# A change to a kernel

A Trainium2 kernel in raw Bass. Each change is traced through the code before it is run; then its result is given, and at the end why.

## The inputs

From the reference program:

~~~python
D_MODEL = 1024
BATCH = 1
SEQ = 512
DEPTH = 1
N_META = 16
BLOCK = 128
META_PAD = BLOCK - N_META
HEAD_DIM = 64
SB_HEADS = (D_MODEL // 2) // HEAD_DIM
RWKV_HEADS = (D_MODEL // 2) // HEAD_DIM
SB_WIDTH = SB_HEADS * HEAD_DIM
RWKV_WIDTH = RWKV_HEADS * HEAD_DIM
MIX_WIDTH = SB_WIDTH + RWKV_WIDTH
D_FF = 2816
W_LORA = 32
A_LORA = 32
G_LORA = 96
N_RWKV_COLS = 3 * RWKV_WIDTH + W_LORA + A_LORA + G_LORA
IN_COLS = 3 * SB_WIDTH + N_RWKV_COLS
RMS_EPS = 1e-6
LNX_EPS = 64e-5
GRID_W = 64
A_HEADS = 4
B_HEADS = 8
NA_ROWS_MAX = 8
NA_COLS = 16
C_HEADS = 8
C_KV_HEADS = 2
WINDOW = 128
T5_BUCKETS = 32
T5_MAX_DIST = 128
N_BRANCH = 3
BRANCH_W = 512
A_COLS = 3 * A_HEADS * 2 * HEAD_DIM
B_COLS = 3 * B_HEADS * HEAD_DIM
C_COLS = (C_HEADS + 2 * C_KV_HEADS) * HEAD_DIM
IN_COLS_2 = A_COLS + B_COLS + C_COLS
EPS = 1e-6
NEG = -1e30
_drawn_inputs = setup_inputs
def setup_inputs(seed=0):
    out = dict(first_inputs(seed))
    for name, value in second_inputs(seed + 1).items():
        if name != "x":
            out[name + "_2"] = value
    return out
def setup_inputs(seed=0):
    import zlib
    import numpy as np
    out = dict(_drawn_inputs(seed))
    spreads = {}
    factors = {'ffn1_norm': 4.651,
     'mix_norm': 2.909,
     'rwkv_w_up': 3.522,
     'rwkv_k_k': 20.167,
     'rwkv_k_a': 2.77,
     'rwkv_lnx_w': 21.291,
     'rwkv_lnx_b': 21.362,
     'ffn2_norm': 6.824,
     'lambda_q2_2': 4.614,
     'lambda_k2_2': 175.288,
     'subln_gain_2': 2.885,
     'sink_logits_2': 66.333,
     'norm_ffn2_2': 3.049}
    for name, (base, spread) in spreads.items():
        noise = np.random.default_rng([zlib.crc32(name.encode()), seed]).standard_normal(out[name].shape)
        drawn = base * np.exp(spread * noise) if base else spread * noise
        out[name] = __import__('jax').numpy.asarray(drawn.astype(out[name].dtype))
    for name, factor in factors.items():
        out[name] = (out[name] * factor).astype(out[name].dtype)
    return out
~~~

## The kernel

This version passes the check below. Parts that the changes do not touch are left out, as marked.

~~~python
import itertools
import math
from contextlib import ExitStack
import numpy as np
import concourse.bass as bass
from concourse import mybir
F32 = mybir.dt.float32
F32R = mybir.dt.float32r
ALU = mybir.AluOpType
ACT = mybir.ActivationFunctionType
AX = mybir.AxisListType
D = 1024
DT = D // 128
NM, SEQ = 16, 512
L = NM + SEQ
HALF = L // 2
DFF = 2816
FT = DFF // 128
HD = 64
# ... lines 20 to 23 left out
CH = 64
# ... lines 25 to 28 left out
NR, NSPLIT = 4, 3
SLOT = 1024
NREL = L + SEQ - 1
FRONT = CH - NM
LP = FRONT + L
VECS = {}
def _vec_columns():
    at = 0
# ... lines 37 to 42 left out
        at += n
    return at
# ... lines 45 to 51 stand in the diff
    + [f"level_{b}" for b in LEVELS])}
C_RESET = C_CHUNK + 64 * len(CHUNK)
NCONST = C_RESET + L
def shape_constants():
    c = np.zeros((128, NCONST), np.float32)
    p, f = np.arange(128)[:, None], np.arange(128)[None, :]
    def put(name, m):
        c[:, CONSTS[name]:CONSTS[name] + 128] = m
# ... lines 60 to 65 stand in the diff
    put("sb_mask", np.where(f == 127, -NEG, np.where(f < p, 0.0, NEG)))
    def put_chunk(name, m):
        c[:, CHUNK[name]:CHUNK[name] + CH] = m
    s, t = p % CH, np.arange(CH)[None, :]
# ... lines 70 to 122 left out
SEMAPHORES = (
    ["load", "cst", "eps", "small", "gate_up", "rows", "stored"]
    + [f"x{k}" for k in range(DT)] + [f"w_in{i}" for i in range(NR)]
    + ["w_hi", "w_lo", "w_used",
# ... lines 127 to 130 left out
       "kn", "lora", "sig", "asig", "ksq", "lw", "ran", "dec", "dinv", "knorm", "am", "kp", "rk", "rkb", "kroot",
       "ends", "chi", "rho", "bonus", "guard", "rec", "kk", "kappa", "kap", "beta",
       "cleared", "scored", "nb", "xc", "fscored", "turned", "bcv", "t1", "tu", "xv", "vh",
# ... lines 134 to 145 stand in the diff
           "g_scaled": ("nb", 9), "g_prod": ("xc", 9), "g_sum": ("t1", 9), "m_lo": ("rs", 9),
           "qk2": ("qk", 8), "v_out2": ("v_out", 5)}
class Waits:
    def __init__(self, engine, sems):
        self.engine, self.sems, self.passed = engine, sems, {}
    def wait_ge(self, name, value):
        if value > self.passed.get(name, 0):
            self.passed[name] = value
            self.engine.wait_ge(self.sems[name], value + GOES_ON.get(name, ("", 0))[1])
def taken_in_turn(takes, slots):
    at = {}
    for i, (name, _) in enumerate(takes):
        at[name] = (i % slots, takes[i - slots][1] if i >= slots else ("load", 0))
    return at
ROOTS = [2, 4, 5, 6, 8, 10, 11, 12]
# ... lines 161 to 165 left out
def mixer_units():
    units = [("a", h, i) for h in range(4) for i in range(4)]
    for p in range(4):
        units += [("b", p, g) for g in range(4)]
        if p == 0:
            units.append(("root", 0, 0))
# ... lines 172 to 182 stand in the diff
    def event(name, *keys):
        made[name] = made.get(name, 0) + 1
        for key in keys:
            count[name, key] = made[name]
    for u, step in mixer_order(units, "PE"):
        kind, h, i = u
        heads = kind in ("a", "b", "c")
        if step == "scores" and kind == "a":
            event("a_z", (u, 0))
        if step == "scores" and heads:
            event("a_z", (u, 1))
        if step == "turn" and kind != "root":
# ... lines 195 to 202 stand in the diff
        if step == "pt" and heads:
            event("a_pt")
            event("a_pt", u)
        if step == "pt" and kind == "fin":
            event("yh", h)
        if step == "exp" and heads:
            event("a_exp", (u, 0))
            event("a_exp", (u, 1))
            if kind == "c":
                event("a_sexp", u)
        if step == "square" and kind == "a":
            event("a_sq", u)
        if step == "yh" and kind in ("b", "c") and i == 3:
# ... lines 216 to 222 stand in the diff
                event("a_min", (u, 0))
                event("a_min", (u, 1))
            event("a_sum", (u, 0))
            event("a_sum", (u, 1))
# ... lines 227 to 230 left out
        if step == "join" and kind in ("a", "b", "c"):
            if kind == "c":
                event("a_den", u)
# ... lines 234 to 240 stand in the diff
            event("yl", (4 if kind == "b" else 8) + h)
    return count
def build(nc, dram, out):
    ctx = ExitStack()
    with ctx:
        S = {name: ctx.enter_context(nc.semaphore("s_" + name)) for name in SEMAPHORES}
# ... lines 247 to 250 left out
        def place(name, at, *shape, dtype=F32):
            n = -(-int(np.prod(shape)) // 8) * 8
            assert at % 8 == 0 and at + n <= total_cols, (name, at, n, total_cols)
            while name in names:
                name += "_"
            names.add(name)
            t = nc.alloc_sbuf_tensor_at(name, [128, *shape], dtype, offset=base + 4 * at)
            return t[tuple(slice(None) for _ in range(len(shape) + 1))], at + n
        X, at = place("X", 0, DT, L)
        WR, at = place("WR", at, NR, SLOT)
        WH, at = place("WH", at, NSPLIT, SLOT, dtype=F32R)
        WL, at = place("WL", at, NSPLIT, SLOT, dtype=F32R)
        CST, at = place("CST", at, NCONST)
        VEC, at = place("VEC", at, NVEC)
        RT, at = place("RT", at, L)
        TMP, at = place("TMP", at, 4, L)
        SM, at = place("SM", at, 64)
        ENDS, at = place("ENDS", at, 4, 1 + SEQ // CH)
        EPSV = SM[:, 62:64]
        RCOL = SM[:, 56:61]
        AT_N = at
        NHI, at = place("NHI", at, DT, L, dtype=F32R)
        NLO, at = place("NLO", at, DT, L, dtype=F32R)
        FREE = at
        ACC, _ = place("ACC", (total_cols - L) // 8 * 8, L)
        HH, at = place("HH", FREE, FT, L, dtype=F32R)
        HL, at = place("HL", at, FT, L, dtype=F32R)
        PS = ctx.enter_context(nc.psum_tensor("PS", [128, 8, 512], F32))
        bias_rows = nc.dram_tensor("bias_rows", [2, 12, NREL], F32).ap()
        Y, KEEP = place("Y", FREE, DT, L)
        QK, at = place("QK", KEEP, 8, L)
        V, at = place("V", at, 5, 512)
        AT_RKV = at
        GAP = AT_RKV - KEEP
        CHANNELS, at = place("CHANNELS", KEEP, GAP + 12 * LP)
        RKV = CHANNELS[:, GAP:].rearrange("p (a n) -> p a n", a=12)
        WA, at = place("WA", at, L)
        XG, AFTER_XG = place("XG", at, L)
        RAW, _ = place("RAW", AFTER_XG, 2, L + 1)
        LORA, _ = place("LORA", AFTER_XG + 4 * L, 2, 512)
        KEEPS, at = place("KEEPS", AT_N, 4, 1344)
        PROD, at = place("PROD", at, 1344)
        RENEW, at = place("RENEW", at, 1344)
        assert at <= FREE
        AFTER, _ = place("AFTER", AFTER_XG, 1792)
        TURNED = [TMP.rearrange("p a n -> p (a n)")[:, 0:1792], AFTER]
        KAPPA, BETA = (CHANNELS[:, 4 * LP * i:4 * LP * (i + 1)].rearrange("p (a n) -> p a n", a=4) for i in range(2))
        LORA_G, at = place("LORA_G", KEEP + 8 * LP, 512)
        ST, at = place("ST", at, 2, 4, HD)
        assert at <= AT_RKV
        BOTH = CHANNELS[:, 0:2 * GAP].rearrange("p (w n) -> p w n", w=2)
        KROOT, _ = place("KROOT", AFTER_XG + 4 * L + 1024, HALF)
        BONUS, AFTER_BONUS = place("BONUS", AFTER_XG, 4, L)
        DEC, at = place("DEC", AT_N, 4, L)
        T, at = place("T", at, 12, L)
# ... lines 306 to 308 left out
        KAPPA_T, BETA_T = KAPPA[:, :, FRONT:LP], BETA[:, :, FRONT:LP]
        chunk_homes = []
        flat_tmp = TMP.rearrange("p a n -> p (a n)")
        def chunk_home(s, at, small):
# ... lines 313 to 316 left out
            if small is None:
                rest = []
# ... lines 319 to 321 left out
            else:
                rest = [flat_tmp[:, small + 256 * i:small + 256 * i + 256].rearrange("p (a n) -> p a n", a=4)
# ... lines 324 to 326 left out
        at = chunk_home(0, AT_N, None)
        at = chunk_home(1, at, None)
        at = chunk_home(2, at, 0)
        assert at <= FREE
        at = chunk_home(3, AFTER_BONUS, 768)
# ... lines 332 to 340 stand in the diff
        VA, at = place("VA", at, 5, 512)
        VB, at = place("VB", at, 5, 512)
        VC, AFTER_V = place("VC", at, 5, 128)
        ROWS, at = place("ROWS", AFTER_V, 2, NREL)
        HOT, at = place("HOT", at, NREL)
        TAB, at = place("TAB", at, 12)
        WIN, at = place("WIN", at, NREL)
        YL, at = place("YL", AFTER_V, 12, SEQ, dtype=F32R)
        VT, _ = place("VT", AFTER_V + 8 * SEQ - 64, 4, L)
        OA, _ = place("OA", AFTER_V + 8 * SEQ, 16, 128)
        VMB, at = place("VMB", at, 6, 128)
        STAT, at = place("STAT", at, 6, 5, 2)
        NSINK, at = place("NSINK", at, NH)
        NORMS, at = place("NORMS", at, 4, 16)
        SQUARED, at = place("SQUARED", at, 128)
# ... lines 356 to 362 stand in the diff
        assert at <= AFTER_V
        P, at = place("P", AT_N, 6, L)
        PT, at = place("PT", at, 2, 896)
        HANK, at = place("HANK", at, 2, 912)
        BIAS, at = place("BIAS", at, 3, 544)
        assert at <= FREE
        SINK = SM[:, 8:16]
        def cst(name, rows=128, cols=128):
            return CST[0:rows, CONSTS[name]:CONSTS[name] + cols]
        def vec(name, i=0, lo=0, hi=128):
            return VEC[lo:hi, VECS[name] + i:VECS[name] + i + 1]
        def pcols(pair, R, lo=0, hi=128):
# ... lines 375 to 388 left out
        U = unit_places(dram)
        scale = HD ** -0.5
        def ffn_takes(f):
            s = FFN[f][5]
            takes = []
# ... lines 394 to 399 left out
        def heads_takes(root, sem):
            first = [(("head", sem, 0), (sem, 1)), (("root", root), ("rt", ROOTS[root]))]
            return first + [(("head", sem, i), (sem, i + 1)) for i in range(1, 8)]
        def qk2_made(i):
            return ("qk2", i + 1 + min(max(i - 7, 0), 12))
        def value_takes(name, copies, sem):
            return [((name, x), (sem, copies)) for x in range(3)]
        prep_order = [("lora", 0, 0), ("lora", 0, 1), ("ss",), ("lora", 1, 0), ("lora", 1, 1), ("ksp", 0), ("lora", 2, 0),
                      ("lora", 2, 1), ("ksp", 1), ("lora", 3, 0), ("lora", 3, 1), ("ksp", 2), ("ksp", 3), ("bs", 0),
# ... lines 409 to 414 stand in the diff
        takes = []
# ... lines 416 to 425 stand in the diff
        takes += [(("head", "qk2", i), qk2_made(i)) for i in range(8, 21)]
        takes += [(("b_t", x), ("v_out2", 13)) for x in range(4)]
        takes += [(("head", "qk2", i), qk2_made(i)) for i in range(21, 26)] + value_takes("c_v", 18, "v_out2")
        takes += [(("lam",), ("lam", 3))]
        pair_of.update(taken_in_turn(takes, 4))
        takes = []
# ... lines 432 to 437 left out
            return [(("h", f, m), ("h_lo", FT * f + m + 1)) for m in range(FT)]
        def square_tmp(s):
# ... lines 440 to 446 stand in the diff
        takes += square_tmp(6) + ffn_tmp(3) + square_tmp(7)
        tmp_of = taken_in_turn(takes, 4)
# ... lines 449 to 452 left out
        units = mixer_units()
        count = mixer_counts(units)
        heads_of = [u for u in units if u[0] in ("a", "b", "c")]
        place_of = {u: k for k, u in enumerate(heads_of)}
        fin_after = {u: sum(v in place_of for v in units[:units.index(u)]) for u in units if u[0] == "fin"}
        after_fin = {u: v for v, u in zip(units, units[1:]) if v[0] == "fin"}
        def ahead(u, n):
            k = place_of[u] - n
            return heads_of[k] if k >= 0 else None
# ... lines 462 to 465 left out
        def pe_product(e, q, pair_name, parts, halves, R, done, ready=None):
# ... lines 467 to 469 left out
            for name, n in parts:
                i = U[name]
                q.wait_ge("w_lo", i + 1)
                wh, wl = WH[:, i % NSPLIT, :], WL[:, i % NSPLIT, :]
                for k in range(n):
                    if ready:
                        q.wait_ge(*ready(kt))
                    hi, lo = halves(kt)
# ... lines 478 to 522 left out
        def act_split(e, q, i):
            if i < len(plan):
                w = plan[i][1].shape[1]
                q.wait_ge(f"w_in{i % NR}", 16 * (i // NR + 1))
                q.wait_ge("w_used", i - NSPLIT + 1)
                e.activation(WH[:, i % NSPLIT, 0:w], WR[:, i % NR, 0:w], ACT.Copy).then_inc(S["w_hi"], 1)
        def dve_split(e, q, i):
            if i < len(plan):
                w = plan[i][1].shape[1]
                q.wait_ge("w_hi", i + 1)
                e.tensor_tensor(WL[:, i % NSPLIT, 0:w], WR[:, i % NR, 0:w],
                                WH[:, i % NSPLIT, 0:w].bitcast(F32), ALU.subtract).then_inc(S["w_lo"], 1)
# ... lines 535 to 734 left out
        for kind, p in ("z", 0), ("z", 1), ("t", 0), ("z", 2), ("v", 0), ("t", 1), ("z", 3), ("v", 1), ("t", 2), ("v", 2), ("t", 3), ("v", 3):
# ... lines 736 to 893 left out
                e.tensor_tensor_scan(RAN, CST[:, C_RESET:C_RESET + L], SIG, 0.0, ALU.mult, ALU.add).then_inc(S["ran"], 1)
# ... lines 895 to 1090 left out
        def four(bank, w=64):
# ... lines 1092 to 1119 left out
        def dve_rwkv(e, q):
            for c, k in mixed_order:
# ... lines 1122 to 1129 left out
                if k == 1:
# ... lines 1131 to 1137 left out
                    ident = CST[:, CHUNK["ident"]:CHUNK["ident"] + CH].unsqueeze(1).broadcast_to([128, 8, CH])
# ... lines 1139 to 1150 left out
                if k == 13:
                    q.wait_ge("ks", c + 1)
                    q.wait_ge("vh", c + 1)
                    e.tensor_tensor(RS, four(chunk_bank["ks", c][0]), VH, ALU.add).then_inc(S["rs"], 1)
                if k == 15:
                    q.wait_ge("updated", c + 1)
                    e.tensor_tensor(STT, four(chunk_bank["update", c][0]), ST[:, c % 2], ALU.add).then_inc(S["grown"], 1)
                    q.wait_ge("grown", c + 1)
                    q.wait_ge("outs", c - 1)
                    e.tensor_tensor(ST[:, 1 - c % 2], STT, ENDS[:, :, c:c + 1].broadcast_to([128, 4, HD]),
                                    ALU.mult).then_inc(S["state"], 1)
        def pool_rwkv(e, q):
            q.wait_ge("rho", 4)
            for c, k in mixed_order:
                NB, XC, TU, BCV, LT, PM, VH = chunk_homes[c % 4]
                if 3 <= k < 13 and k % 2 == 1:
                    x = (k - 3) // 2
                    q.wait_ge("nb", c + 1)
# ... lines 1169 to 1258 stand in the diff
        def row_bank(i):
            return 2 * pair_of["brow", i // 2][0] + i % 2
        grid_tiles = ([slice(0, NM)] + [slice(NM + 128 * t, NM + 128 * t + 128) for t in range(4)]
# ... lines 1262 to 1375 left out
        def probs(u, x):
            kind, h, i = u
            if kind == "a":
                return P[:, p_slot(u) + x, :]
            total = NM + 128 * blocks_of(u)
            return P[:, p_slot(u):p_slot(u) + 2, :].rearrange("p a n -> p (a n)")[:, x * total:(x + 1) * total]
        def parts_of(u, x):
            w = 128 * blocks_of(u)
            return (slice(0, w), slice(w, w + NM)) if x == 0 else (slice(NM, NM + w), slice(0, NM))
# ... lines 1385 to 1391 stand in the diff
            return NORMS[:, 0, place_of[u]:place_of[u] + 1]
        def window_of(u):
# ... lines 1394 to 1397 left out
        def halves_of_heads(p):
            return [slice(HD * x, HD * x + HD) for x in range(2)]
        def value_tile(u, x, y):
            kind, h, i = u
            if kind == "c":
                g = h // 2
                return VC[:, 1 + max(i - 1, 0) + y, HD * g:HD * g + HD]
            cols = slice(128 * h + HD * x, 128 * h + HD * x + HD)
            if i in (0, 3):
                return VB[:, 1 + (2 if i == 3 else 0) + y, cols]
            return VBO[:, i - 1 + y, cols]
        def pe_mixers(e, q):
# ... lines 1410 to 1412 left out
            for u, step in mixer_order(units, "PE"):
                kind, h, i = u
# ... lines 1415 to 1421 stand in the diff
                    if kind == "a":
                        e.transpose(PS[0:NM, 5, 384:512], P[:, slot, 0:NM], cst("ident"))
# ... lines 1424 to 1436 left out
                if step == "turn" and kind == "fin":
                    q.wait_ge("f_scl", count["f_scl", u])
                    q.wait_ge("a_pt", 2 * fin_after[u])
                    if u in after_fin:
                        q.wait_ge("yl", count["yl", after_fin[u][1]])
                    for y in range(4):
                        last = e.transpose(PS[:, 4, 128 * y:128 * y + 128], OA[:, 4 * h + y, :], cst("ident"))
                    last.then_inc(S["a_turn"], 1)
# ... lines 1445 to 1453 stand in the diff
                            last = e.matmul(o, PT[:, slot, 128 * y:128 * y + 128], VA[:, 1 + y, 128 * h:128 * h + 128],
# ... lines 1455 to 1476 stand in the diff
                        for half in range(2):
                            cols = slice(half * HALF, (half + 1) * HALF)
                            if ahead(u, 1):
                                done = "a_sum" if half else "a_min"
                                q.wait_ge(done, count[done, (ahead(u, 1), 1)])
# ... lines 1482 to 1487 left out
                    else:
                        before = ahead(u, 1 if ahead(u, 2)[0] == "a" and ahead(u, 1)[0] == "a" else 2)
                        q.wait_ge("a_sum", count["a_sum", (before, 1)])
# ... lines 1491 to 1496 left out
        def act_mixers(e, q):
            for u, step in mixer_order(units, "ACT"):
                kind, h, i = u
                heads = kind in ("a", "b", "c")
                if step == "pt" and heads:
                    slot, n = place_of[u] % 2, blocks_of(u)
# ... lines 1503 to 1515 left out
                if step == "pt" and kind == "fin":
                    q.wait_ge("a_turn", count["a_turn", u])
                    q.wait_ge("lam", 5)
                    e.activation(YH[:, h, :], PS[:, 4, :], ACT.Copy, scale=SM[:, 5:6]).then_inc(S["yh"], 1)
                if step == "exp" and heads:
                    for x in range(2):
# ... lines 1522 to 1524 left out
                        e.activation(p, p, ACT.Exp, bias=stat(u, 0, x), scale=-1.0, accum_out=into).then_inc(S["a_exp"], 1)
                    if kind == "c":
                        q.wait_ge("a_sink", count["a_sink", u])
                        e.activation(stat(u, 3, 0, 2), stat(u, 3, 0, 2), ACT.Exp).then_inc(S["a_sexp"], 1)
                if step == "square" and kind == "a":
                    k = place_of[u]
                    q.wait_ge("a_y", count["a_y", u])
                    if ahead(u, 1):
# ... lines 1533 to 1544 stand in the diff
            q.wait_ge("a_z", count["a_z", (u, 0 if kind == "a" else 1)])
            if ahead(u, 3):
                q.wait_ge("a_turn", count["a_turn", ahead(u, 3)])
            if kind == "a":
                strip, loaded = strip_of(u)
                q.wait_ge(*loaded)
                for half in range(2):
                    cols = slice(half * HALF, (half + 1) * HALF)
                    bias = backwards(strip, 527 + 128 * i - half * HALF, [(1, HALF)])
                    q.wait_ge("a_z", count["a_z", (u, half)])
                    for x in range(2):
                        if half:
                            q.wait_ge("a_min", count["a_min", (u, x)])
# ... lines 1558 to 1567 left out
            if kind == "c":
# ... lines 1569 to 1572 left out
                for x in range(2):
                    head = 2 * h + x
                    part = parts_of(u, x)[1]
# ... lines 1576 to 1579 left out
                for x in range(2):
                    q.wait_ge("a_min", count["a_min", (u, x)])
                    part = parts_of(u, x)[0]
                    e.tensor_tensor_reduce(probs(u, x)[:, part], PS[:, banks[x], part],
                                           backwards(strip, 448 * x + 383 - skip, [(1, w)]), -1.0, stat(u, 1, x),
                                           ALU.add, ALU.min, stat(u, 0, x)).then_inc(S["a_sum"], 1)
                q.wait_ge("a_sum", count["a_sum", (u, 1)])
                e.tensor_tensor(stat(u, 3, 0, 2), stat(u, 0, 0, 2), SINK[:, 2 * h:2 * h + 2],
                                ALU.add).then_inc(S["a_sink"], 1)
        def dve_mixers(e, q):
# ... lines 1590 to 1592 left out
            for u, step in mixer_order(units, "DVE"):
                kind, h, i = u
                heads = kind in ("a", "b", "c")
# ... lines 1596 to 1611 stand in the diff
                    q.wait_ge("a_sq", 16)
                    e.tensor_tensor(NORMS[:, 2, :], NORMS[:, 0, :], NORMS[:, 0, :], ALU.mult).then_inc(S["vr_sum"], 1)
                    q.wait_ge("vr_sum", 1)
                    e.scalar_tensor_tensor(out=NORMS[:, 2, :], in0=NORMS[:, 2, :], scalar=128 * EPS,
                                           in1=NORMS[:, 1, :], op0=ALU.mult, op1=ALU.add).then_inc(S["vr_sum"], 1)
                if step == "soft" and kind == "fin":
                    oa = OA[:, 4 * h:4 * h + 4, :]
                    by = NORMS[:, 3, 4 * h:4 * h + 4]
                    by = bass.AP(tensor=by.tensor, offset=by.offset, ap=[list(by.ap[0]), [1, 4], [0, 128]])
                    q.wait_ge("vr_inv", 1)
                    e.tensor_tensor(oa, oa, by, ALU.mult).then_inc(S["f_scl"], 1)
                if step == "join" and kind == "a":
                    slot = p_slot(u)
                    q.wait_ge("a_exp", count["a_exp", (u, 1)])
                    e.reciprocal(stat(u, 4, 1), stat(u, 2, 1)).then_inc(S["a_inv"], 1)
                    q.wait_ge("lam", 4)
                    q.wait_ge("a_inv", count["a_inv", u])
# ... lines 1629 to 1631 left out
                    e.scalar_tensor_tensor(out=P[:, slot, :], in0=P[:, slot + 1, :], scalar=stat(u, 3, 1),
                                           in1=P[:, slot, :], op0=ALU.mult, op1=ALU.add).then_inc(S["a_scl"], 1)
                if step == "join" and kind in ("b", "c"):
                    q.wait_ge("a_exp", count["a_exp", (u, 1)])
                    if kind == "c":
                        q.wait_ge("a_sexp", count["a_sexp", u])
                        e.tensor_tensor(stat(u, 2, 0, 2), stat(u, 2, 0, 2), stat(u, 3, 0, 2),
# ... lines 1639 to 1644 stand in the diff
                if step == "finlo" and kind == "fin":
                    q.wait_ge("yh", count["yh", h])
                    e.scalar_tensor_tensor(out=YL[:, h, :], in0=PS[:, 4, :], scalar=SM[:, 5:6],
                                           in1=YH[:, h, :].bitcast(F32), op0=ALU.mult,
                                           op1=ALU.subtract).then_inc(S["yl"], 1)
                if step == "yl" and kind in ("b", "c") and i == 3:
                    k = (4 if kind == "b" else 8) + h
# ... lines 1652 to 1662 stand in the diff
            if s >= 2:
                before = ("a", s - 2, 3) if s < 6 else ("c", s - 6, 3)
                q.wait_ge("a_sum", count["a_sum", (before, 1)])
# ... lines 1666 to 1675 left out
        def sync_bias(e, q, b):
            if b >= 3:
                q.wait_ge("a_sum", count["a_sum", (("b", (b - 3) // 4, (b - 3) % 4), 1)])
            slot = BIAS[:, b % 3, 0:1]
# ... lines 1680 to 1895 left out
    def put(name, cols):
        vecs[:cols.shape[0], VECS[name]:VECS[name] + cols.shape[1]] = cols
# ... lines 1898 to 1927 left out
    for n, at in (("a", 0), ("b", 1536)):
# ... lines 1929 to 1942 left out
        first = min(max(c - 8, 0), 48)
        at = 8 * (first - SEEN[g])
# ... lines 1945 to 1947 left out
def kernel(**inputs):
# ... lines 1949 to 1952 left out
    dram = {k: nc.dram_tensor(f"in_{k}", v.shape, F32, kind="ExternalInput").ap() for k, v in arrays.items()}
# ... lines 1954 to 1958 left out
~~~

## The check

Each version is built for the chip and then run in the instruction-level simulator with its race detector on. The run must end, and the outputs must be finite and agree with the reference within bounds. A version can fail by a data race, a semaphore race, a deadlock, NaN or inf, wrong values, a read of memory that it has not written, or a refusal by the build. The simulator fills memory that was never written with NaN and refuses most reads of bytes that still belong to an earlier tile.

## Change 1, to the kernel above

~~~diff
--- before.py
+++ after.py
@@ -45,7 +45,7 @@
 NVEC = _vec_columns()
 LEVELS = [2, 4, 8, 16, 32]
 CONSTS = {name: 128 * i for i, name in enumerate(
-    ["ident", "ones", "pair_ones", "sb_mask", "head_of", "of_head_0", "of_head_1", "of_head_2", "of_head_3"])}
+    ["ident", "ones", "pair_ones", "sb_mask", "head_of", "of_head_0", "of_head_1", "of_head_2", "of_head_3", "center"])}
 C_CHUNK = 128 * len(CONSTS)
 CHUNK = {name: C_CHUNK + 64 * i for i, name in enumerate(
     ["neg_strict", "incl", "strict", "incl_again", "first_t", "first_u", "ident", "ident_again"]
@@ -60,6 +60,7 @@
     put("ident", p == f)
     put("ones", 1)
     put("pair_ones", p // CH == f // CH)
+    put("center", (p == f) - (p // CH == f // CH) / CH)
     put("head_of", f % 32 == 2 * (f // 32) + p // CH)
     for i in range(4):
         put(f"of_head_{i}", p % 32 == 2 * i + f // CH)
@@ -134,12 +135,12 @@
        "lt", "half", "pm", "corner", "ks", "rs", "solved", "sa", "updated", "outs", "grown", "state", "yb",
        "y_hi", "y_lo",        "rowc", "lam",
               "hank0", "hank1", "rpb0", "rpb1", "rpb2", "bias",
-       "v_moved", "v_turn", "a_min", "a_sink", "a_sq", "a_yt", "f_scl"])
+       "v_moved", "v_turn", "a_min", "a_sink", "a_sq", "f_scl"])
 GOES_ON = {"m1": ("lora", 8), "m2": ("knorm", 5), "gated": ("rkb", 4), "a_z": ("sb_z", 24),
            "a_turn": ("sb_turn", 32), "a_val": ("sb_val", 4), "brow": ("xv", 9), "mean": ("sig", 4), "csq": ("asig", 4),
            "sdev": ("ksq", 4), "a_exp": ("sb_keep", 24), "a_sexp": ("tanh", 2), "a_pt": ("sb_pt", 32),
            "vr_root": ("dinv", 4), "g_sig": ("bcv", 18), "m_hi": ("vh", 9),
-           "yh": ("kroot", 1), "cen": ("kn", 1), "srec": ("lw", 0), "nt1": ("ran", 4), "nt2": ("am", 4),
+           "yh": ("kroot", 1), "over": ("kn", 1), "srec": ("lw", 0), "nt1": ("ran", 4), "nt2": ("am", 4),
            "fin": ("kp", 4), "a_sum": ("sb_scan", 8), "vr_sum": ("sb_diff", 8),
            "a_y": ("rk", 4), "a_den": ("chi", 4), "a_inv": ("rho", 4), "a_scl": ("bonus", 4),
            "a_nl": ("guard", 1), "vr_inv": ("rec", 1), "yl": ("ends", 4),
@@ -172,11 +173,11 @@
         elif p < 3:
             units += [("fin", 2 * p - 2, 0), ("fin", 2 * p - 1, 0)]
     return units + [("c", p, i) for p in range(4) for i in range(4)]
-STEPS = {"PE": [(3, "turn"), (4, "values"), (6, "yturn"), (0, "scores")],
-         "ACT": [(3, "pt"), (1, "exp"), (5, "square"), (7, "yh")],
-         "DVE": [(5, "out"), (1, "soft"), (2, "join"), (3, "finlo"), (7, "yl")]}
+STEPS = {"PE": [(3, "turn"), (4, "values"), (0, "scores")],
+         "ACT": [(3, "pt"), (1, "exp"), (5, "square"), (5, "yh")],
+         "DVE": [(5, "out"), (1, "soft"), (2, "join"), (3, "finlo"), (5, "yl")]}
 def mixer_order(units, engine):
-    return [(units[r - late], step) for r in range(len(units) + 7) for late, step in STEPS[engine]
+    return [(units[r - late], step) for r in range(len(units) + 5) for late, step in STEPS[engine]
             if 0 <= r - late < len(units)]
 def mixer_counts(units):
     count, made = {}, {}
@@ -195,8 +196,6 @@
             event("a_turn", u)
         if step == "values" and heads:
             event("a_val", u)
-        if step == "yturn" and kind in ("b", "c"):
-            event("a_yt", u)
     for u, step in mixer_order(units, "ACT"):
         kind, h, i = u
         heads = kind in ("a", "b", "c")
@@ -216,7 +215,7 @@
             event("yh", (4 if kind == "b" else 8) + h)
     for u, step in mixer_order(units, "DVE"):
         kind, h, i = u
-        if step == "out" and kind in ("a", "b", "c"):
+        if step == "out" and kind == "a":
             event("a_y", u)
         if step == "soft" and kind in ("a", "b", "c"):
             if kind in ("a", "c"):
@@ -234,7 +233,9 @@
             event("a_inv", u)
             if kind == "a":
                 event("a_nl", u)
-                event("a_scl", u)
+            else:
+                event("a_scl")
+            event("a_scl", u)
         if step == "finlo" and kind == "fin":
             event("yl", h)
         if step == "yl" and kind in ("b", "c") and i == 3:
@@ -332,9 +333,8 @@
         assert at <= (total_cols - L) // 8 * 8
         RS, SA = (flat_tmp[:, 1536 + 256 * i:1792 + 256 * i].rearrange("p (a n) -> p a n", a=4) for i in range(2))
         STT, _ = place("STT", KEEP + 8 * LP + 1024, 4, HD)
-        CEN, at = place("CEN", AFTER_BONUS, 2, L)
-        SQ2, at = place("SQ2", at, 2, L)
-        MEAN, at = place("MEAN", at, 2, L)
+        CEN, at = place("CEN", AFTER_BONUS, 4, L)
+        HROOT, _ = place("HROOT", at, 128)
         YHI, _ = place("YHI", KEEP, DT, L, dtype=F32R)
         YLO, _ = place("YLO", AT_RKV, DT, L, dtype=F32R)
         QK2, at = place("QK2", FREE, 22, L)
@@ -356,7 +356,6 @@
         assert at <= total_cols
         flat = TMP.rearrange("p a n -> p (a n)")
         VBO = flat[:, 0:1536].rearrange("p (a n) -> p a n", a=3)
-        O = flat[:, 1536:1792].rearrange("p (a n) -> p a n", a=2)
         YH, at = place("YH", FREE, 12, SEQ, dtype=F32R)
         MH, at = place("MH", at, DT, SEQ, dtype=F32R)
         ML, at = place("ML", at, DT, SEQ, dtype=F32R)
@@ -409,6 +408,7 @@
                       ("bs", 1), ("bs", 2), ("bs", 3)]
         free_of_prep = {"lora": lambda c, x: (("sig", "asig")[x], c + 1), "ss": lambda: ("kroot", 1),
                         "ksp": lambda c: ("kk", c + 1), "bs": lambda c: ("bonus", c + 1)}
+        PARTED = 3
         pair_of = taken_in_turn(
             ffn_takes(0) + heads_takes(1, "qk") + value_takes("in_v", 5, "v_out")
             + [(("shift", i), ("sh_raw", i + 1)) for i in range(14)], 4)
@@ -416,10 +416,7 @@
         takes = [(name, free_of_prep[name[0]](*name[1:])) for name in prep_order]
         pair_of.update(taken_in_turn(takes, 4))
         takes = []
-        for g in range(2):
-            for name, sem in (("m1", "mean"), ("m2", "sdev"), ("ggate", "fin")):
-                takes += [((name, c), (sem, c + 1)) for c in (2 * g, 2 * g + 1)]
-        takes += [(("w_out", m), ("w_added", m + 1)) for m in range(DT)]
+        takes += [(("w_out", m), ("w_added", m + 1)) for m in range(PARTED, DT)]
         takes += ffn_takes(1) + [(("root", 3), ("rt", ROOTS[3]))] + ffn_takes(2)
         takes += heads_takes(5, "qk2") + value_takes("a_v", 5, "v_out2")
         takes += [(("brow", x), ("rowc", 3)) for x in range(2)]
@@ -440,7 +437,7 @@
             return [(("sq", s, k), ("acc", 7 * s + k)) for k in range(1, DT)]
         takes = square_tmp(0) + ffn_tmp(0) + square_tmp(1) + [(("shift", i), ("sh_mix", i + 1)) for i in range(14)]
         takes += square_tmp(2) + ffn_tmp(1) + square_tmp(3) + square_tmp(4) + ffn_tmp(2) + square_tmp(5)
-        takes += [(("kept", x), ("a_yt", 32)) for x in range(4)]
+        takes += [(("kept", x), ("a_val", 48)) for x in range(4)]
         for m in range(DT):
             takes += [(("g", m, 0), ("g_sum", 2 * m + 1)), (("g", m, 1), ("g_sum", 2 * m + 2)),
                       (("g", m, 2), ("m_lo", m + 1))]
@@ -1169,90 +1166,124 @@
                     q.wait_ge("half", pm_at[c, x - 1] if x else 0)
                     q.wait_ge("lt", pm_at[c, x] - 1)
                     e.tensor_tensor(LT, NB[:, :, 0], chunk_const(f"level_{LEVELS[x]}"), ALU.mult).then_inc(S["lt"], 1)
-        steps_6 = [(y, c) for g in range(2) for y in range(6) for c in (2 * g, 2 * g + 1)]
-        def across(e, pair, lhs, rhs):
-            return e.matmul(PS[:, 2 * pair, 0:SEQ], lhs, rhs, start=True, stop=True)
+        CEN_BANK, GATE_BANK, SUM_BANK = (0, 1, 2, 3), (4, 6, 4, 6), 6
+        PART_BANK = (5, 7, 1)
+        def out_bank(name, m):
+            return PART_BANK[m] if name == "w_out" and m < PARTED else 2 * pair_of[name, m][0]
+        def pe_out_part(e, q, m, k, first):
+            i = U["w_out", m]
+            q.wait_ge("w_lo", i + 1)
+            q.wait_ge("y_lo", k + 1)
+            wh, wl = WH[:, i % NSPLIT, 128 * k:128 * k + 128], WL[:, i % NSPLIT, 128 * k:128 * k + 128]
+            hi, lo = YHI[:, k, NM:L], YLO[:, k, NM:L]
+            o = PS[:, out_bank("w_out", m), :]
+            e.matmul(o, wh, hi, start=first, stop=False, skip_group_check=True)
+            e.matmul(o, wh, lo, start=False, stop=False, skip_group_check=True)
+            return e.matmul(o, wl, hi, start=False, stop=k == DT - 1, skip_group_check=True)
         def pe_head_norm(e, q):
-            for y, c in steps_6:
-                yt = Y[:, 4 + c, NM:L]
-                if y == 0:
-                    pair, free = pair_of["m1", c]
-                    q.wait_ge("yb", 8)
-                    q.wait_ge("state", 9)
-                    q.wait_ge(*free)
-                    across(e, pair, cst("pair_ones"), yt).then_inc(S["m1"], 1)
-                if y == 2:
-                    pair, free = pair_of["m2", c]
-                    q.wait_ge("csq", c + 1)
-                    q.wait_ge(*free)
-                    across(e, pair, cst("pair_ones"), SQ2[:, c % 2, NM:L]).then_inc(S["m2"], 1)
-                if y == 4:
-                    pair, free = pair_of["ggate", c]
-                    q.wait_ge("gate_up", 16)
-                    q.wait_ge(*free)
-                    across(e, pair, LORA_G[0:96, 128 * c:128 * c + 128], XG[0:96, NM:L]).then_inc(S["gated"], 1)
+            q.wait_ge("yb", 8)
+            q.wait_ge("state", 9)
+            for c in range(4):
+                e.matmul(PS[:, CEN_BANK[c], :], cst("center"), Y[:, 4 + c, NM:L], start=True,
+                         stop=True).then_inc(S["m1"], 1)
+            for c in range(4):
+                q.wait_ge("csq", c + 1)
+                for a in range(4):
+                    last = e.matmul(PS[32 * a:32 * a + 32, SUM_BANK, 0:128], cst("head_of")[:, 32 * c:32 * c + 32],
+                                    TMP[:, c, NM + 128 * a:NM + 128 * a + 128], start=c == 0, stop=c == 3)
+            last.then_inc(S["m2"], 1)
+            for k in range(4):
+                pe_out_part(e, q, 0, k, k == 0)
+            q.wait_ge("mean", 4)
+            q.wait_ge("srec", 1)
+            for c in range(4):
+                for a in range(4):
+                    rows = slice(32 * a, 32 * a + 8)
+                    last = e.matmul(PS[:, CEN_BANK[a], 128 * c:128 * c + 128], cst(f"of_head_{c}")[rows, :],
+                                    HROOT[rows, :], start=c == 0, stop=True, skip_group_check=True)
+            last.then_inc(S["over"], 1)
+            q.wait_ge("gate_up", 16)
+            q.wait_ge("sdev", 1)
+            for c in range(4):
+                if c == 2:
+                    for k in range(4):
+                        pe_out_part(e, q, 1, k, k == 0)
+                    q.wait_ge("nt1", 4)
+                    for k in range(4):
+                        pe_out_part(e, q, 2, k, k == 0)
+                if c >= 2:
+                    q.wait_ge("fin", c - 1)
+                e.matmul(PS[:, GATE_BANK[c], :], LORA_G[0:96, 128 * c:128 * c + 128], XG[0:96, NM:L], start=True,
+                         stop=True).then_inc(S["gated"], 1)
         def act_head_norm(e, q):
+            act_split(e, q, U["w_out", 2])
+            q.wait_ge("state", 9)
+            for c in range(4):
+                q.wait_ge("m1", c + 1)
+                e.activation(TMP[:, c, NM:L], PS[:, CEN_BANK[c], :], ACT.Square).then_inc(S["csq"], 1)
+            for c in range(4):
+                e.activation(CEN[:, c, NM:L], PS[:, CEN_BANK[c], :], ACT.Copy, scale=vec("lnx_w", c)).then_inc(S["mean"], 1)
+            q.wait_ge("m2", 1)
+            e.activation(HROOT, PS[:, SUM_BANK, 0:128], ACT.Sqrt, bias=EPSV[:, 1:2], scale=1.0 / HD).then_inc(S["sdev"], 1)
+            for c in range(4):
+                q.wait_ge("fin", c + 1)
+                e.activation(YHI[:, 4 + c, NM:L], Y[:, 4 + c, NM:L], ACT.Copy).then_inc(S["y_hi"], 1)
+        def dve_head_norm(e, q):
+            dve_split(e, q, U["w_out", 2])
             q.wait_ge("outs", 8)
             q.wait_ge("state", 9)
+            for k in range(4):
+                e.tensor_copy(YHI[:, k, NM:L], Y[:, k, NM:L]).then_inc(S["y_hi"], 1)
+                q.wait_ge("y_hi", k + 1)
+                e.tensor_tensor(YLO[:, k, NM:L], Y[:, k, NM:L], YHI[:, k, NM:L].bitcast(F32),
+                                ALU.subtract).then_inc(S["y_lo"], 1)
+            q.wait_ge("sdev", 1)
+            e.reciprocal(HROOT, HROOT).then_inc(S["srec"], 1)
+            q.wait_ge("over", 1)
             for c in range(4):
-                e.activation(YHI[:, c, NM:L], Y[:, c, NM:L], ACT.Copy).then_inc(S["y_hi"], 1)
-            for y, c in steps_6:
-                i, yt = c % 2, Y[:, 4 + c, NM:L]
-                if y == 1:
-                    q.wait_ge("m1", c + 1)
-                    q.wait_ge("fin", c - 1)
-                    e.activation(MEAN[:, i, NM:L], PS[:, 2 * pair_of["m1", c][0], 0:SEQ], ACT.Copy,
-                                 scale=1.0 / HD).then_inc(S["mean"], 1)
-                if y == 2:
-                    q.wait_ge("cen", c + 1)
-                    e.activation(SQ2[:, i, NM:L], CEN[:, i, NM:L], ACT.Square).then_inc(S["csq"], 1)
-                if y == 3:
-                    q.wait_ge("m2", c + 1)
-                    e.activation(MEAN[:, i, NM:L], PS[:, 2 * pair_of["m2", c][0], 0:SEQ], ACT.Sqrt, bias=EPSV[:, 1:2],
-                                 scale=1.0 / HD).then_inc(S["sdev"], 1)
-                if y == 4:
-                    q.wait_ge("fin", c + 1)
-                    e.activation(YHI[:, 4 + c, NM:L], yt, ACT.Copy).then_inc(S["y_hi"], 1)
-        def dve_head_norm(e, q):
-            for c in range(4):
-                q.wait_ge("y_hi", c + 1)
-                e.tensor_tensor(YLO[:, c, NM:L], Y[:, c, NM:L], YHI[:, c, NM:L].bitcast(F32),
+                part = CEN[:, c, NM:L].rearrange("p (a n) -> p a n", a=4)
+                e.tensor_tensor(part, part, PS[:, 0:4, 128 * c:128 * c + 128], ALU.mult).then_inc(S["nt1"], 1)
+            def finish(c):
+                q.wait_ge("nt1", c + 1)
+                e.scalar_tensor_tensor(out=CEN[:, c, NM:L], in0=CEN[:, c, NM:L], scalar=vec("lnx_b", c),
+                                       in1=BONUS[:, c, NM:L], op0=ALU.add, op1=ALU.add).then_inc(S["nt2"], 1)
+                q.wait_ge("nt2", c + 1)
+                q.wait_ge("gated", c + 1)
+                e.tensor_tensor(Y[:, 4 + c, NM:L], CEN[:, c, NM:L], PS[:, GATE_BANK[c], :], ALU.mult).then_inc(S["fin"], 1)
+            def rest(c):
+                q.wait_ge("y_hi", 4 + c + 1)
+                e.tensor_tensor(YLO[:, 4 + c, NM:L], Y[:, 4 + c, NM:L], YHI[:, 4 + c, NM:L].bitcast(F32),
                                 ALU.subtract).then_inc(S["y_lo"], 1)
-            for y, c in steps_6:
-                i, yt = c % 2, Y[:, 4 + c, NM:L]
-                if y == 2:
-                    q.wait_ge("mean", c + 1)
-                    e.tensor_tensor(CEN[:, i, NM:L], yt, MEAN[:, i, NM:L], ALU.subtract).then_inc(S["cen"], 1)
-                if y == 4:
-                    q.wait_ge("sdev", c + 1)
-                    e.reciprocal(MEAN[:, i, NM:L], MEAN[:, i, NM:L]).then_inc(S["srec"], 1)
-                    q.wait_ge("srec", c + 1)
-                    e.scalar_tensor_tensor(out=CEN[:, i, NM:L], in0=CEN[:, i, NM:L], scalar=vec("lnx_w", c),
-                                           in1=MEAN[:, i, NM:L], op0=ALU.mult, op1=ALU.mult).then_inc(S["nt1"], 1)
-                    q.wait_ge("nt1", c + 1)
-                    e.scalar_tensor_tensor(out=CEN[:, i, NM:L], in0=CEN[:, i, NM:L], scalar=vec("lnx_b", c),
-                                           in1=BONUS[:, c, NM:L], op0=ALU.add, op1=ALU.add).then_inc(S["nt2"], 1)
-                    q.wait_ge("nt2", c + 1)
-                    q.wait_ge("gated", c + 1)
-                    e.tensor_tensor(yt, CEN[:, i, NM:L], PS[:, 2 * pair_of["ggate", c][0], 0:SEQ], ALU.mult).then_inc(S["fin"], 1)
-                if y == 5:
-                    q.wait_ge("y_hi", 4 + c + 1)
-                    e.tensor_tensor(YLO[:, 4 + c, NM:L], yt, YHI[:, 4 + c, NM:L].bitcast(F32),
-                                    ALU.subtract).then_inc(S["y_lo"], 1)
+            finish(0)
+            finish(1)
+            rest(0)
+            finish(2)
+            rest(1)
+            finish(3)
+            rest(2)
+            rest(3)
         def pe_out(e, q, name, halves, ready):
-            for m in range(DT):
+            parted = PARTED if name == "w_out" else 0
+            for k in range(4, DT):
+                for m in range(parted):
+                    last = pe_out_part(e, q, m, k, False)
+                    if k == DT - 1:
+                        last.then_inc(S["w_used"], 1)
+            for m in range(parted, DT):
                 pe_product(e, q, (name, m), [((name, m), DT)], halves, REAL, "w_used", ready if m == 0 else None)
         def act_out(e, q, name, gain, s, first):
             for m in range(DT):
-                act_split(e, q, U[name, m] + 2)
+                if name != "w_out" or m > 0:
+                    act_split(e, q, U[name, m] + 2)
                 q.wait_ge("w_added", first + m + 1)
                 act_gained(e, q, gain, m, REAL)
                 act_square(e, q, s, m, REAL)
         def dve_out(e, q, name, gain, ng, first):
             for m in range(DT):
-                dve_split(e, q, U[name, m] + 2)
+                if name != "w_out" or m > 0:
+                    dve_split(e, q, U[name, m] + 2)
                 q.wait_ge("w_used", U[name, m] + 1)
-                e.tensor_tensor(X[:, m, NM:L], PS[:, 2 * pair_of[name, m][0], 0:SEQ], X[:, m, NM:L],
+                e.tensor_tensor(X[:, m, NM:L], PS[:, out_bank(name, m), 0:SEQ], X[:, m, NM:L],
                                 ALU.add).then_inc(S["w_added"], 1)
                 dve_gained(e, q, ng, gain, m, REAL)
         row_parts = [(i, 512 * i, min(512, NREL - 512 * i)) for i in range(3)]
@@ -1385,7 +1416,15 @@
         def score_banks(u):
             return [0, 1] if u[0] == "a" else [2 * (place_of[u] % 2) + x for x in range(2)]
         def out_of(u):
-            return PS[:, 6 + place_of[u] % 2 if u[0] == "a" else 6, 0:128]
+            kind, h, i = u
+            return PS[:, 6 + place_of[u] % 2, 0:128] if kind == "a" else PS[:, 6 + h % 2, 128 * i:128 * i + 128]
+        def out_free(u):
+            kind, h, i = u
+            if kind == "a":
+                return ("a_y", count["a_y", ahead(u, 2)] if ahead(u, 2) else 0)
+            if kind == "b" and h < 2:
+                return ("a_y", 15 + h)
+            return ("yl", count["yl", (4 if kind == "b" else 8) + h - 2])
         def stat(u, field, x, n=1):
             return STAT[:, place_of[u] % 6, field, x:x + n]
         def l_first(u):
@@ -1415,7 +1454,7 @@
                 heads = kind in ("a", "b", "c")
                 if step == "turn" and heads:
                     slot, n = p_slot(u), blocks_of(u)
-                    q.wait_ge(*(("a_scl", count["a_scl", u]) if kind == "a" else ("a_exp", count["a_exp", (u, 1)])))
+                    q.wait_ge("a_scl", count["a_scl", u])
                     q.wait_ge("a_pt", 2 * place_of[u])
                     if u in after_fin:
                         q.wait_ge("yl", count["yl", after_fin[u][1]])
@@ -1445,9 +1484,7 @@
                 if step == "values" and heads:
                     slot, n, o = place_of[u] % 2, blocks_of(u), out_of(u)
                     q.wait_ge("a_pt", count["a_pt", u])
-                    before = ahead(u, 2 if kind == "a" or ahead(u, 1)[0] == "a" else 1)
-                    if before:
-                        q.wait_ge("a_y", count["a_y", before])
+                    q.wait_ge(*out_free(u))
                     if kind == "a":
                         e.matmul(o, PT[0:NM, slot, 768:896], VA[0:NM, 0, 128 * h:128 * h + 128], start=True, stop=False)
                         for y in range(n):
@@ -1455,22 +1492,14 @@
                                             start=False, stop=y == n - 1)
                     else:
                         q.wait_ge("v_moved", 64)
-                        e.matmul(o, PT[0:2 * NM, slot, 768:896], VMB[0:2 * NM, h if kind == "b" else 4 + h // 2, :],
-                                 start=True, stop=False)
-                        for x in range(2):
-                            for y in range(n):
+                        e.matmul(o, VMB[0:2 * NM, h if kind == "b" else 4 + h // 2, :], PT[0:2 * NM, slot, 768:896],
+                                 start=True, stop=False, skip_group_check=True)
+                        for y in range(n):
+                            for x, rows in enumerate(halves_of_heads(h)):
                                 at = 256 * x + 128 * y if kind == "b" else 384 * x + 128 * y
-                                last = e.matmul(o[:, HD * x:HD * x + HD], PT[:, slot, at:at + 128], value_tile(u, x, y),
-                                                start=False, stop=x == 1 and y == n - 1)
+                                last = e.matmul(o[rows], value_tile(u, x, y), PT[:, slot, at:at + 128], start=False,
+                                                stop=y == n - 1, skip_group_check=True)
                     last.then_inc(S["a_val"], 1)
-                if step == "yturn" and kind in ("b", "c"):
-                    q.wait_ge("a_y", count["a_y", u])
-                    if u == ("b", 0, 0):
-                        q.wait_ge("a_y", 16)
-                    elif i == 0:
-                        q.wait_ge("yl", count["yl", (4 if kind == "b" else 8) + h - 1])
-                    e.transpose(PS[:, 7, 128 * i:128 * i + 128], O[:, place_of[u] % 2, :],
-                                cst("ident")).then_inc(S["a_yt"], 1)
                 if step == "scores" and heads:
                     banks = score_banks(u)
                     if kind == "a":
@@ -1533,12 +1562,12 @@
                         q.wait_ge("a_sq", count["a_sq", ahead(u, 1)])
                     e.activation(SQUARED, OA[:, k, :], ACT.Square, accum_out=NORMS[:, 1, k:k + 1]).then_inc(S["a_sq"], 1)
                 if step == "yh" and kind in ("b", "c") and i == 3:
-                    q.wait_ge("a_yt", count["a_yt", u])
+                    q.wait_ge("a_val", count["a_val", u])
                     if kind == "b":
                         e.activation(YH[:, 4 + h, :].rearrange("p (r c) -> p c r", r=8),
-                                     PS[:, 7, :].rearrange("p (c r) -> p c r", r=8), ACT.Copy).then_inc(S["yh"], 1)
+                                     PS[:, 6 + h % 2, :].rearrange("p (c r) -> p c r", r=8), ACT.Copy).then_inc(S["yh"], 1)
                     else:
-                        e.activation(YH[:, 8 + h, :], PS[:, 7, :], ACT.Copy).then_inc(S["yh"], 1)
+                        e.activation(YH[:, 8 + h, :], PS[:, 6 + h % 2, :], ACT.Copy).then_inc(S["yh"], 1)
         def dve_soft(e, q, u):
             kind, h, i = u
             banks, slot = score_banks(u), p_slot(u)
@@ -1596,16 +1625,6 @@
                 if step == "out" and kind == "a":
                     q.wait_ge("a_val", count["a_val", u])
                     e.tensor_copy(OA[:, place_of[u], :], out_of(u)).then_inc(S["a_y"], 1)
-                if step == "out" and kind in ("b", "c"):
-                    k = place_of[u]
-                    q.wait_ge("a_val", count["a_val", u])
-                    q.wait_ge("a_inv", count["a_inv", u])
-                    if ahead(u, 2)[0] != "a":
-                        q.wait_ge("a_yt", count["a_yt", ahead(u, 2)])
-                    by = stat(u, 4, 0, 2)
-                    by = bass.AP(tensor=by.tensor, offset=by.offset, ap=[list(by.ap[0]), [1, 2], [0, HD]])
-                    e.tensor_tensor(O[:, k % 2, :].rearrange("p (x d) -> p x d", x=2),
-                                    out_of(u).rearrange("p (x d) -> p x d", x=2), by, ALU.mult).then_inc(S["a_y"], 1)
                 if step == "soft" and heads:
                     dve_soft(e, q, u)
                 if step == "soft" and kind == "root":
@@ -1639,6 +1658,9 @@
                                         ALU.add).then_inc(S["a_den"], 1)
                         q.wait_ge("a_den", count["a_den", u])
                     e.reciprocal(stat(u, 4, 0, 2), stat(u, 2, 0, 2)).then_inc(S["a_inv"], 1)
+                    q.wait_ge("a_inv", count["a_inv", u])
+                    for x in range(2):
+                        e.tensor_scalar(probs(u, x), probs(u, x), stat(u, 4, x), None, ALU.mult).then_inc(S["a_scl"], 1)
                 if step == "finlo" and kind == "root":
                     q.wait_ge("vr_root", 1)
                     e.reciprocal(NORMS[:, 3, :], NORMS[:, 2, :]).then_inc(S["vr_inv"], 1)
@@ -1652,11 +1674,11 @@
                     q.wait_ge("yh", count["yh", k])
                     if kind == "b":
                         e.tensor_tensor(YL[:, k, :].rearrange("p (r c) -> p c r", r=8),
-                                        PS[:, 7, :].rearrange("p (c r) -> p c r", r=8),
+                                        PS[:, 6 + h % 2, :].rearrange("p (c r) -> p c r", r=8),
                                         YH[:, k, :].bitcast(F32).rearrange("p (r c) -> p c r", r=8),
                                         ALU.subtract).then_inc(S["yl"], 1)
                     else:
-                        e.tensor_tensor(YL[:, k, :], PS[:, 7, :], YH[:, k, :].bitcast(F32),
+                        e.tensor_tensor(YL[:, k, :], PS[:, 6 + h % 2, :], YH[:, k, :].bitcast(F32),
                                         ALU.subtract).then_inc(S["yl"], 1)
         def sync_strip(e, q, kind, h):
             s = h if kind == "a" else 4 + h
~~~

### Trace

1. The hunks in order.
 - CONSTS gains "center": CST grows by 128 columns.
 - `put("center", ...)` fills it.
 - "a_yt" goes; GOES_ON has "over" on "kn" where "cen" was.
 - STEPS loses "yturn"; "yh" and "yl" move from 7 rounds late to 5.
 - Counts: a_y only for kind a; a_scl twice for b and c.
 - CEN becomes 4 x L; HROOT is new; SQ2, MEAN and O go.
 - pair_of drops m1, m2, ggate and w_out 0..2; "kept" frees on a_val 48.
 - The head norm is rewritten over banks 0-7, with w_out 0..2 begun inside it (banks 5, 7, 1).
 - pe_out, act_out and dve_out follow.
 - Mixers: b and c outputs are made transposed in banks 6 and 7; P is normalised in "join".

2. Head norm arithmetic. `center` is symmetric, identity minus 1/64 within each 64-block, so bank c holds y minus its head mean. `head_of[:, 32c:32c+32]` has a one at column 2c + p//64, so bank 6, row 32a+2c+x, gathers the sum of squares of head 2c+x for token block a. Rows 8..31 of each quadrant get zeros, so HROOT is written on all 128 rows and its root is positive through the bias. `of_head_c` picks row 2c + f//64, and bank a, columns 128c, receives the factor for tokens 128a..128a+127. DVE reads `PS[:, 0:4, 128 * c:128 * c + 128]` against CEN split with a=4: the same token blocks. The values agree.

3. Do the start flags lose sums? In bank 6 the four outputs start at partitions 0, 32, 64, 96, each with start at c=0. The Trainium skill (PSUM) makes the zero region bank x written quadrants, so the four groups are independent, even interleaved. The "over" matmuls start at c=0 per bank; for c=1..3 the bits of the new columns are clear, so they overwrite. Row tiles 0/32/64/96 go to banks 0/1/2/3 and stay there, so no two row tiles of this step share a bank.

4. Bank ordering. ACT reads banks 0..3 for Square, then Copy; PE overwrites them after `mean` 4. Bank 6 is read by Sqrt; PE waits `sdev` 1 before gate c=1. Gate c=2 reuses bank 4 after `fin` 1, gate c=3 bank 6 after `fin` 2. Bank 1 (w_out 2) starts after `nt1` 4, the last DVE read of banks 0..3. Later, w_out 3..6 take pairs 0..3, banks 0, 2, 4, 6, with free ("load", 0). Could w_out 5 strike gate 2's unread bank 4? `pe_out_part` with k=7 has waited `y_lo` 8, which comes from rest(3), after finish(3). w_out 7 waits w_added 4, made by w_out 3. Ordered.

5. Does the head norm deadlock? PE needs nt1 4, which needs over, already issued. finish(0) and finish(1) need gated 1 and 2, given before the c=2 pause. rest(0) needs y_hi 5, made by ACT after fin 1. finish(2) needs gated 3, whose PE wait is fin 1; finish(3) needs gated 4, behind fin 2. rest(3) needs y_hi 8, behind fin 4. All can proceed.

6. Weights. w_out 0, 1, 2 fill the three WH/WL slots. The split of w_out 2 waits w_used = U[w_out,0], all earlier products. In act_out, m=0 skips its split and m=1 splits w_out 3, needing w_out 0 used, which PE marks at k=7, m=0. Each index is split once, in order.

7. Memory. CEN and HROOT sit inside the old six-L span. TMP held chunk homes, RS and SA; ACT's Square waits m1, and PE issued m1 after yb 8 and state 9. YHI is now written on DVE for k<4, after `outs` 8 and `state` 9, as ACT used to. The Y[0..3] writers are in left-out lines; the stick-breaking buffers KEEPS and PROD are overlaid by DEC and T, which prepare the recurrence, so those outputs appear to be complete long before. y_hi gets 4 DVE increments, then ACT's, each behind fin.

8. Space. CST grows 512 bytes per partition. NVEC, base and total_cols are in left-out lines, so the total cannot be formed. The head norm region shrinks; the mixer region after YL shifts by 128 columns and is under `assert at <= total_cols`. This is a residual risk only.

9. Mixer schedule. Indices: a 0..15, b0 16..19, root 20, b1 21..24, fin0-1 25..26, b2 27..30, fin2-3 31..32, b3 33..36, c from 37. `out_free`: b0 waits a_y 15 (place 14, bank 6), b1 a_y 16 (bank 7). b2's values run in round 31 and wait b0's yl, round 24. c0 (round 41) waits yl key 6, b2, round 35; c1 waits b3's, round 41 against 45; c2 waits c0's, round 45 against 49. No cycle. yl waits yh, so both reads of a bank end before its rewrite, and ACT and DVE never overlap there.

10. Values. `e.matmul(o, VMB[0:2 * NM, ...], PT[0:2 * NM, slot, 768:896], start=True...)` clears bits over the whole bank for each i. Do columns of i-1 suffer? Only bits clear; the data stays, and that unit's sums are finished. Then `o[rows]` with M=64 at partitions 0 and 64 accumulates on bits just set. The result is V^T P^T, the layout that yturn used to make.

11. Normalisation. Queries lie on partitions of P, so `stat(u, 4, x)` per row is right; it follows a_inv, which for c follows a_den with the sink. The two increments match event("a_scl") then event("a_scl", u). The turn waits that count, so PE reads scaled P. STAT is reused after 6 units, well past join.

12. Earlier yh/yl writes. YH[4..7] covers FREE+2048..4096, inside QK2 0..7 (to 4224), whose branch-a scores end in round 15; b0's yh is round 24. YH[8..11] covers QK2 7..11; c0's yh is round 45, b3's scores round 36. YL[8..11] covers OA, last read by fin3's turn in round 35. "kept" at a_val 48 is 16+16+16, the full count.

13. Weighing: no step leads to a failure. The riskiest new access is w_out 0..2 and the gates sharing banks 0..7 with the norm; `q.wait_ge("nt1", 4)`, `q.wait_ge("fin", c - 1)` and the y_lo 8 wait close it. The unseen space sum remains the chief doubt. The forecast is a pass.

Verdict before the run: it passes the check (chance of passing: 82 in 100).

### Result

The version passed the check. It also gave the right result on a Trainium2 chip.

## Why change 1 passed

A near version failed with a data race:

~~~text
PsumBankConflict: PSUM bank conflict (core 0): DVE READ(PS) and the earlier PE WRITE(PS) both use PSUM bank 0, partitions 0-31, and nothing orders them: the earlier instruction is PE instruction #6840 and engine DVE is only synchronized with PE instructions through #6828.
Prior Instruction I-11529 :  PE Matmult out=[dt.float32@PS_set:[[4096, 128], [1, 512]]] in=[dt.float32r@YHI_107_set+1600:[[4224, 128], [1, 512]], dt.float32r@WL_52_set+1408:[[3072, 128], [1, 128]]] start_tensor_calc=False stop_tensor_calc=False tile_size=(128, 128) tile_position=(0, 0) 
[cut]
~~~

From that version to this one:

~~~diff
--- before.py
+++ after.py
@@ -1167,6 +1167,6 @@
                     q.wait_ge("lt", pm_at[c, x] - 1)
                     e.tensor_tensor(LT, NB[:, :, 0], chunk_const(f"level_{LEVELS[x]}"), ALU.mult).then_inc(S["lt"], 1)
-        CEN_BANK, GATE_BANK, SUM_BANK = (0, 2, 4, 6), (5, 7, 5, 7), 7
-        PART_BANK = (1, 3, 0)
+        CEN_BANK, GATE_BANK, SUM_BANK = (0, 1, 2, 3), (4, 6, 4, 6), 6
+        PART_BANK = (5, 7, 1)
         def out_bank(name, m):
             return PART_BANK[m] if name == "w_out" and m < PARTED else 2 * pair_of[name, m][0]
@@ -1243,5 +1243,5 @@
             for c in range(4):
                 part = CEN[:, c, NM:L].rearrange("p (a n) -> p a n", a=4)
-                e.tensor_tensor(part, part, PS[:, 0:8:2, 128 * c:128 * c + 128], ALU.mult).then_inc(S["nt1"], 1)
+                e.tensor_tensor(part, part, PS[:, 0:4, 128 * c:128 * c + 128], ALU.mult).then_inc(S["nt1"], 1)
             def finish(c):
                 q.wait_ge("nt1", c + 1)
~~~

The fragile place is the bank set for the three early w_out products. `out_bank` gives m = 0, 1, 2 their bank from `PART_BANK`, and every later m gets `2 * pair_of[name, m][0]`. The pair list now begins at w_out 3, so w_out 3 to 6 take banks 0, 2, 4, 6, and each is free at once: `taken_in_turn` gives the first four ("load", 0). Nothing there makes w_out 3 wait for DVE to read w_out 2. The line that keeps it right is `PART_BANK = (5, 7, 1)`: odd banks that no later `w_out` product takes.

The near version had `PART_BANK = (1, 3, 0)`, so w_out 2 sat in bank 0, which w_out 3 also takes. Its message names a PE write to bank 0 with `YHI` at 1600 = 3·528+16, so k = 3, and a WL operand. That is the twelfth matmul of a product, and #6840 is twelve after #6828. So #6828 is likely the last matmul of w_out 2, which gives `w_used`, and the DVE read is likely `dve_out`'s add for m = 2.

The rule is from the message and the Trainium skill (PSUM): two engines on one bank and quadrant must be ordered.

The trace in hindsight. The forecast was right. Step 4 did most of the work: it named banks 0, 2, 4, 6 for w_out 3 to 6 with free ("load", 0), and ordered them against the gates and the norm. It did not ask whether those banks meet `PART_BANK`, the question on which the near version failed; the banks 5, 7, 1 answer it. Step 7's account of who writes `Y[0..3]`, step 8's space total and step 12's use of `QK2` rested on left-out lines; the pass settles the space and those overlaps for this version.

To carry over. When some results get fixed PSUM banks and their neighbours keep a rotating allocator, list the allocator's first banks and check that none equals a fixed bank whose reader has not yet finished.
